# A change to a kernel

A Trainium2 kernel in raw Bass. Each change is traced through the code before it is run; then its result is given, and at the end why.

## The inputs

From the reference program:

~~~python
D_MODEL = 1024
BATCH = 1
SEQ = 256
DEPTH = 1
D_MIX = D_MODEL
D_ATT = D_MIX // 2
ATT_HEAD_DIM = 64
ATT_HEADS = D_ATT // ATT_HEAD_DIM
D_MLSTM = D_MIX - D_ATT
MLSTM_HEADS = 4
MLSTM_HEAD_DIM = D_MLSTM // MLSTM_HEADS
IN_WIDTH = 3 * D_ATT + 4 * D_MLSTM + 2 * MLSTM_HEADS
MOBA_BLOCK = 256
MOBA_TOPK = 3
MOBA_Q_CHUNK = 32
ROPE_THETA = 10000.0
MLSTM_CHUNK = 128
CONV_WIDTH = 4
N_GROUPS = 4
EXPERTS_PER_GROUP = 8
N_EXPERTS = N_GROUPS * EXPERTS_PER_GROUP
TOP_K_EXPERTS = 2
D_EXPERT = 512
MOE_BLOCK_ROWS = 256
NORM_EPS = 1e-6
NEG_INF = -1e30
DEPTH_2 = 2
N_MEM = 256
EPS = 1e-6
SEQ_WIDTH = 2 * D_MODEL
XA_HEADS = 4
XA_HEAD_DIM = D_MODEL // XA_HEADS
XA_WIDTH = XA_HEADS * XA_HEAD_DIM
MIX_WIDTH = SEQ_WIDTH + XA_WIDTH
GLA_HEADS = 4
GLA_DK = (D_MODEL // 2) // GLA_HEADS
GLA_DV = SEQ_WIDTH // GLA_HEADS
GLA_RANK = 16
GLA_TAU = 16.0
GLA_CHUNK = 64
S5_GROUP = 16
S5_GROUPS = SEQ_WIDTH // S5_GROUP
S5_STATE = 64
S5_CHUNK = 128
S5_DT_MIN = 1e-3
S5_DT_MAX = 1e-1
def setup_inputs(seed=0):
    out = dict(first_inputs(seed))
    for name, value in second_inputs(seed + 1).items():
        if name != "x":
            out[name + "_2"] = value
    return out
def setup_inputs(seed=0):
    import zlib
    import numpy as np
    out = dict(_drawn_inputs(seed))
    spreads = {}
    factors = {'norm1_g': 5.428,
     'conv_b': 8.0,
     'attn_out_g': 7.101,
     'mlstm_out_g': 8.0,
     'norm2_g': 3.912,
     'b_rg': 8.0,
     'b_re': 7.808,
     'norm_w_2': 3.109,
     'mem_norm_w_2': 8.0,
     'gla_gate_bias_2': 2.916,
     'gla_out_norm_w_2': 6.811,
     's5_lam_re_2': 200.0,
     's5_b_glu_2': 64.0,
     'final_norm_w_2': 22.489,
     's5_lam_im_2': 25.304,
     's5_log_step_2': 27.68,
     's5_b_re_2': 35.664,
     's5_b_im_2': 35.544,
     's5_c_re_2': 35.08,
     's5_c_im_2': 35.136}
    for name, (base, spread) in spreads.items():
        noise = np.random.default_rng([zlib.crc32(name.encode()), seed]).standard_normal(out[name].shape)
        drawn = base * np.exp(spread * noise) if base else spread * noise
        out[name] = jnp.asarray(drawn.astype(out[name].dtype))
    for name, factor in factors.items():
        out[name] = (out[name] * factor).astype(out[name].dtype)
    return out
~~~

## The kernel

This version passes the check below. Parts that the changes do not touch are left out, as marked.

~~~python
from contextlib import ExitStack
import numpy as np
import concourse.bass as bass
from concourse import mybir
F32 = mybir.dt.float32
F32R = mybir.dt.float32r
BF16 = mybir.dt.bfloat16
I32 = mybir.dt.int32
U32 = mybir.dt.uint32
ALU = mybir.AluOpType
ACT = mybir.ActivationFunctionType
AX = mybir.AxisListType.X
P = 128
TOK = 256
TT = TOK // P
# ... lines 16 to 44 left out
CONSTS, N_CONST = layout(("ident", 128), ("iota64", 2 * SLOTS), ("chunk_tri", 128), ("chunk_suffix", 128),
# ... lines 46 to 62 left out
class Core:
    def __init__(self, nc, ctx, dram):
# ... lines 65 to 75 left out
        self.ps = ctx.enter_context(nc.psum_tensor("ps", [P, 8, 512], F32))
# ... lines 77 to 80 left out
    def sb(self, name, shape, dt=F32, ctx=None):
        return (ctx or self.ctx).enter_context(self.nc.sbuf_tensor(name, shape, dt))
# ... lines 83 to 91 left out
    def c(self, name):
        if name in MIX_CONSTS:
            a, b = MIX_CONSTS[name]
            return self.mix_const[:, a:b]
        a, b = CONSTS[name]
        return self.const[:, a:b]
# ... lines 98 to 137 left out
def turn(k, pe, src, nf, dst, turned):
    for f in range(nf):
        for t in range(TT):
            last = pe.transpose(dst[:, f, t * P:(t + 1) * P], src[:, t, f * P:(f + 1) * P], k.c("ident"))
        last.then_inc(turned, 1)
# ... lines 143 to 183 left out
        return self.piece_done, sum(self.tile(q) is None for q, _o in self.pieces[:self.at[p] + 1])
# ... lines 185 to 199 left out
def ada_tile(k, banks, pe, m, crep):
# ... lines 201 to 205 left out
    for i in range(2):
        for j in range(4):
            last = pe.matmul(bank[32 * j:32 * j + 32, :], crep[:, 2 * j + i, :], w[:, 2 * j + i, :],
                             start=(i == 0), stop=(i == 1), skip_group_check=True)
# ... lines 210 to 216 left out
        last = pe.matmul(banks.bank(p)[:, f:f + 1], part[:, f * P:(f + 1) * P], k.c("quarters")[:, 0:1],
                         start=True, stop=True)
# ... lines 219 to 224 left out
def stage_mix(k, a):
    nc, d = k.nc, k.dram
    with ExitStack() as ctx:
        sb = lambda n, s, dt=F32: k.sb(n, s, dt, ctx=ctx)
# ... lines 229 to 237 left out
        hs, hr, den = sb("head_ss", [P, TT, 12]), sb("head_rstd", [P, TT, 12]), sb("den", [P, TT, 4, 1])
# ... lines 239 to 278 left out
        qT = lambda h, t: qk_mT[:, h, 3 + t * P:3 + (t + 1) * P]
        kT = lambda h, t: qk_mT[:, 4 + h, 3 + t * P:3 + (t + 1) * P]
        with nc.Block() as block:
# ... lines 282 to 305 left out
            def _(pe):
# ... lines 307 to 320 left out
                for kk in range(KD):
                    for g in range(2):
                        last = pe.matmul(banks.bank("GT")[32 * g:32 * g + 4, 0:TOK], w_gate[:, kk, 4 * g:4 * g + 4],
                                         k.hT[:, kk, :], start=(kk == 0), stop=(kk == KD - 1), skip_group_check=True)
# ... lines 325 to 333 left out
                for t in range(TT):
                    last = pe.transpose(k.ps[:, 4, t * P:(t + 1) * P], q4[:, t * P:(t + 1) * P], k.c("ident"))
# ... lines 336 to 352 left out
                def turn_p(hp):
# ... lines 354 to 356 left out
                    for h in range(2):
                        for kt in range(2):
                            for t in range(TT):
                                last = pe.transpose(tps[:, h, kt, t * P:(t + 1) * P],
                                                    scores[:, hp % 2, h, t, kt * P:(kt + 1) * P], k.c("ident"))
# ... lines 362 to 402 left out
                for h in range(4):
                    for t in range(TT):
                        last = pe.matmul(sps[:, h, t * P:(t + 1) * P], kT(h, t), qT(h, t), start=True, stop=True)
                last.then_inc(s_raw, 1)
                pe.wait_ge(ops_out, 1)
                for h in range(4):
                    last = pe.transpose(k.ps[:, 4, h * P:(h + 1) * P], kT(h, 0), k.c("ident"))
# ... lines 410 to 426 left out
                for h in range(4):
                    last = pe.matmul(quarter(4, h), qT(h, 1), cst[:, h, :], start=True, stop=True)
                last.then_inc(inter_done, 1)
                ada_tile(k, banks, pe, 8, crep)
                def turn_mix(i):
                    pe.wait_ge(mix_ready, i + 1)
                    for f in range(4):
                        for t in range(TT):
                            last = pe.transpose(fm(4, 2)[:, f, t * P:(t + 1) * P],
                                                mix[:, t, (4 * i + f) * P:(4 * i + f + 1) * P], k.c("ident"))
                    last.then_inc(mix_turned, 1)
                def out_half(i):
                    pe.wait_ge(mixT_ready, i + 1)
                    for n in range(N_OUT):
                        k.wait_tile(pe, TILE_OF[f"O{n}"])
                        w = k.slot(TILE_OF[f"O{n}"])
                        for t in range(TT):
                            for kk in range(4 * i, 4 * i + 4):
                                last = pe.matmul(k.ps[:, 2 * n + t, :], mixT[:, kk, t * P:(t + 1) * P], w[:, kk, :],
                                                 start=(kk == 0), stop=(kk == KD - 1), skip_group_check=True)
# ... lines 447 to 541 left out
            def _(pool):
# ... lines 543 to 547 left out
                for i, (heads, width) in enumerate(((slice(0, 8), 64), (slice(8, 12), 128))):
                    pool.wait_ge(squares, i + 1)
                    pool.tensor_scalar(hr[:, :, heads], hs[:, :, heads], 1.0 / width, EPS, ALU.mult, ALU.add)
# ... lines 551 to 556 left out
            def _(dve):
# ... lines 558 to 694 left out
                def head_norm(i, c, width, heads, gain):
                    dve.tensor_tensor(sq[:, :, c:c + 512], mix[:, :, c:c + 512], mix[:, :, c:c + 512], ALU.mult)
                    dve.drain()
                    for t in range(TT):
                        last = dve.tensor_reduce(hs[:, t, heads], sq[:, t, c:c + 512].rearrange("p (h e) -> p h e", e=width),
# ... lines 700 to 798 left out
def stage_route(k, a):
    with ExitStack() as ctx:
        sb = lambda name, s, dt=F32: k.sb(name, s, dt, ctx=ctx)
# ... lines 802 to 817 left out
        (router_in, norm_f_in, summed, rstd_ready, scaled, turned, h_ready, logits, gap_ready, exp_done, chosen_ready, ranked,
         h_turned, part_ready, rest_ready) = (k.sem(n) for n in names)
        with k.nc.Block() as block:
# ... lines 821 to 841 left out
            def _(pe):
# ... lines 843 to 851 left out
                turn(k, pe, xn, KD, tps, turned)
# ... lines 853 to 862 left out
                for t in range(TT):
                    for f in range(KD):
                        last = pe.transpose(k.ps[:, 2 * t + f // 4, (f % 4) * P:(f % 4 + 1) * P],
                                            k.hT[:, f, t * P:(t + 1) * P], k.c("ident"))
# ... lines 867 to 909 left out
            def _(dve):
# ... lines 911 to 917 left out
                dve.wait_ge(turned, KD)
# ... lines 919 to 999 left out
def stage_experts(k, a):
    S2, HALF = 2 * SLOTS, TILE // 2
    with ExitStack() as ctx:
        sb = lambda name, s, dt=F32: k.sb(name, s, dt, ctx=ctx)
# ... lines 1004 to 1022 left out
        with k.nc.Block() as block:
# ... lines 1024 to 1045 left out
            def _(pe):
# ... lines 1047 to 1054 left out
                def turn_selection(b):
                    for t in range(TT):
                        last = pe.transpose(selT_ps[:, t * P:(t + 1) * P], selw[:, b, t, :], k.c("ident"))
                    last.then_inc(selT_done, 1)
                def scatter(b, t, start=False, stop=False):
                    for n, rows in ((0, lower), (1, upper)):
                        last = pe.matmul(acc[:, t, n, :], selT[rows, b, t * P:(t + 1) * P], y[rows, :],
                                         start=start, stop=stop, skip_group_check=True)
                    return last
                pe.sem_inc(done, DONE0)
# ... lines 1065 to 1069 left out
                pe.sem_inc(selT_done, 1)
                with pe.Fori(0, n_pass) as p:
                    with pe.Fori(0, N_EXP // 2) as i:
                        for b in range(2):
# ... lines 1074 to 1094 left out
                            pe.sem_inc(turn_begun, 1)
                            for f in range(4):
                                last = pe.transpose(actT_ps[:, f, :], act_s[:, f * P:(f + 1) * P],
                                                    k.c("ident")[0:SLOTS, 0:SLOTS])
# ... lines 1099 to 1130 left out
            def _(dve):
# ... lines 1132 to 1142 left out
                dve.sem_inc(zeroed, 1)
                dve.sem_inc(y_ready, 1)
                dve.sem_inc(act_ready, 1)
# ... lines 1146 to 1164 left out
def stage_first_end(k, a):
    with ExitStack() as ctx:
# ... lines 1167 to 1169 left out
        x_ready, summed, rstd_ready, x_normed, scaled, turned = (
            k.sem(s) for s in ("moe_added", "end_summed", "end_rstd_ready", "x_normed", "end_scaled", "end_turned"))
        tps = k.ps[:, 0:4, :].rearrange("p b (f t) -> p (b f) t", f=2)
        with k.nc.Block() as block:
            @block.vector
            def _(dve):
# ... lines 1176 to 1188 left out
                for f in range(KD):
                    dve.wait_ge(turned, 2 * (f // 2) + 2)
# ... lines 1191 to 1203 left out
            def _(pe):
                pe.wait_ge(scaled, TT)
                turn(k, pe, xn, KD, tps, turned)
def first_block(k, a):
    with ExitStack() as ctx:
        rows = k.hold_rows(("b_g1", "b_g2"), ctx)
        a |= {
            "logits": k.sb("logits", [P, TT, 36], ctx=ctx),
            "comb": k.sb("comb", [P, TT, N_EXP + 1], ctx=ctx),
            "rank": k.sb("rank", [P, TT, N_EXP + 1], ctx=ctx),
            "passes": k.sb("passes", [P, 1], I32, ctx=ctx),
            "crep": k.sb("crep", [P, KD, 32], ctx=ctx), "part": k.sb("ada_part", [P, 512], ctx=ctx),
            "expert_landed": [[[k.sem(f"expert_landed_{b}_{j}_{h}") for h in range(2)] for j in range(RING)] for b in range(2)],
            "gate_rows_in": rows,
        }
        with ExitStack() as mixing:
            k.mix_const = k.sb("mix_const", [P, N_MIX_CONST], ctx=mixing)
            stage_mix(k, a)
        a["ring2"] = k.sb("ring2", [P, RING, TILE], ctx=ctx)
        a["h2"] = k.sb("h2", [P, TT, 3, D], BF16, ctx=ctx)
        a["norm_f"] = k.sb("norm_f", [P, D], ctx=ctx)
        stage_route(k, a)
        a["moe"] = k.hT[:].rearrange("p f n -> p (f n)").rearrange("p (t d) -> p t d", t=TT)
        stage_experts(k, a)
        stage_first_end(k, a)
OUT_ORDER = {"gla": ((0, 0), (0, 1), (1, 0), (0, 2), (1, 1), (1, 2)), "s5": ((0, 2), (0, 0), (0, 1), (1, 2), (1, 0), (1, 1))}
class OutProjection:
    def __init__(self, k, name, first, zT, base, ctx, sq=None):
        self.k, self.first, self.zT, self.base, self.order = k, first, zT, base, OUT_ORDER[name]
        self.half_done = k.sem(f"{name}_out_half_done")
        self.added = k.sem(f"{name}_out_added")
        self.summed = k.sem(f"{name}_out_squared")
        self.sq = k.sb(f"{name}_out_sq", [P, 512], ctx=ctx) if sq is None else sq
        self.ss = k.sb(f"{name}_out_ss", [P, TT, 2], ctx=ctx)
        self.rstd = k.sb(f"{name}_out_rstd", [P, TT], ctx=ctx)
        self.rstd_ready = k.sem(f"{name}_out_rstd_ready")
    def bank(self, n, t):
        return self.k.ps[:, self.base + 2 * n + t, :]
    def ends(self, i):
        n = self.order[i][0]
        return all(m != n for m, _kb in self.order[i + 1:])
    def pe_tile(self, pe, i):
        k, (n, kb) = self.k, self.order[i]
        first = all(m != n for m, _kb in self.order[:i])
        k.wait_tile(pe, self.first + i)
        w = k.slot(self.first + i)
        for t in range(TT):
            for kk in range(KD):
                last = pe.matmul(self.bank(n, t), self.zT[:, 8 * kb + kk, t * P:(t + 1) * P], w[:, kk, :],
                                 start=(first and kk == 0), stop=(self.ends(i) and kk == KD - 1), skip_group_check=True)
            if self.ends(i) and t == 0:
                last.then_inc(self.half_done, 1)
        last.then_inc(k.tile_done, 1)
    def dve_add(self, dve, n):
        k = self.k
        for t in range(TT):
            if t == 0:
                dve.wait_ge(self.half_done, n + 1)
            else:
                dve.wait_ge(k.tile_done, self.first + max(i for i in range(6) if self.order[i][0] == n) + 1)
            x = k.x[:, t, n * 512:(n + 1) * 512]
            dve.tensor_tensor(x, x, self.bank(n, t), ALU.add).then_inc(self.added, 1)
    def act_squares(self, act, n):
        for t in range(TT):
            act.wait_ge(self.added, 2 * n + t + 1)
            act.activation(self.sq[:], self.k.x[:, t, n * 512:(n + 1) * 512], ACT.Square,
                           accum_out=self.ss[:, t, n:n + 1]).then_inc(self.summed, 1)
            act.drain()
    def pool_rstd(self, pool):
        pool.wait_ge(self.summed, 4)
        pool.tensor_tensor(out=self.rstd[:], in0=self.ss[:, :, 0], in1=self.ss[:, :, 1], op=ALU.add)
        pool.drain()
        rsqrt_mean(self.k, pool, self.rstd[:], self.rstd[:], D).then_inc(self.rstd_ready, 1)
def stage_gla_layer(k, a):
    with ExitStack() as ctx:
        sb = lambda n, s: k.sb(n, s, ctx=ctx)
        w_rank, w_up, rT = sb("w_rank", [P, KD, 16]), sb("w_up", [16, 512]), sb("rT", [16, TOK])
        rows = k.hold_rows(("gla_bias", "gla_out_g"), ctx)
        xqT, kmT, vm = sb("gla_xqT", [P, 8, TOK]), a["kmT"], a["vm"]
        qk, v, qT, kT = sb("gla_qk", [P, TT, 1024]), sb("gla_v", [P, TT, 2048]), sb("qT", [P, 4, TOK]), sb("kT", [P, 4, TOK])
# ... lines 1284 to 1289 stand in the diff
        p = v[:, 0, :].rearrange("p (i m) -> p i m", i=8)
        pT = v[:, 1, :].rearrange("p (h m t) -> p h m t", h=4, m=2)
        lr, li, ls, th, red, redc, t1, t2, ar, ai = (sb(f"s5_{x}", [P, 64]) for x in (
            "lam_re", "lam_im", "log_step", "th", "red", "redc", "t1", "t2", "ar", "ai"))
        ab, ab_T = sb("s5_ab", [P, 2, 64]), sb("s5_ab_rows_sb", [P, P])
        xn, zT = qk, a["zT"]
        out = OutProjection(k, "gla", T_GLA_OUT, zT, 0, ctx, sq=junk)
        names = ("low_rank_in", "gla_half_done", "half_out_dve", "half_out_act", "r_done", "rT_ready", "g_pre", "g_abs_ready",
                 "g_log_ready", "g_ready", "cum_done", "decay_exp_done", "decayed", "gla_turned", "gla_qkT_ready", "att_done",
                 "att_ready", "state_update_done", "state_ready", "o_tile_out", "o_ready", "o_copied", "o_summed",
                 "o_rstd_ready", "o_normed", "o_turned", "gla_z_ready", "xa0_scored", "xa0_max_ready", "xa0_exp_done",
                 "xa0_p_ready", "xa0_turned", "xa0_pT_ready", "xa0_out_done")
        (low_in, half_done, out_dve, out_act, r_done, rT_ready, g_pre, abs_ready, log_ready, g_ready, cum_done, exp_done,
         dec_ready, turned, qkT_ready, att_done, att_ready, upd_done, state_ready, tile_out, o_ready, o_copied, summed,
         rstd_ready, o_normed, o_turned, z_ready, scored, max_ready, xa_exp_done, p_ready, p_turned, pT_ready,
         xa_out) = (k.sem(n) for n in names)
        lam_in, dt_ready, args_ready, trig_ready, ab_ready, ab_turned, ab_copied, ab_out, s5_scaled, s5_turned = (
            k.sem(x) for x in ("lam_in", "dt_ready", "s5_args_ready", "s5_trig_ready", "s5_ab_ready", "s5_ab_turned",
                               "s5_ab_copied", "s5_ab_out", "s5_norm_scaled", "s5_norm_turned"))
        two = lambda b: k.ps[:, b:b + 2, :]
        fm = lambda x: x.rearrange("p b (f t) -> p (b f) t", f=2)
        lo, hi = k.ps[:, 0:4, :], k.ps[:, 4:8, :]
        s_ps = hi.rearrange("p h (t m) -> p (h t) m", t=2)
        t_ps = hi.rearrange("p h (m t) -> p h m t", m=2)
        kinds = ["tm"] * 6 + ["fm"] * 8
        dsts = [qk[:, :, m * 512:(m + 1) * 512] for m in range(2)] + [v[:, :, m * 512:(m + 1) * 512] for m in range(4)]
        dsts += [zT[:, 4 * m:4 * m + 4, :] for m in range(6)] + [xqT[:, 4 * m:4 * m + 4, :] for m in range(2)]
        DVE_HALVES, Z_HALVES, HALVES = 4, range(12, 24), 28
        def half_bank(i):
            bank = k.ps[:, 6 + i % 2, :]
            return bank if kinds[i // 2] == "tm" else bank.rearrange("p (f t) -> p f t", f=2)
        def half_dst(i):
            d, h = dsts[i // 2], i % 2
            return d[:, h, :] if kinds[i // 2] == "tm" else d[:, 2 * h:2 * h + 2, :]
# ... lines 1324 to 1329 stand in the diff
                sp.dma_start(w_rank[:], k.dram["w_rank"]).then_inc(low_in, 16)
                sp.dma_start(w_up[:], k.dram["w_up"]).then_inc(low_in, 16)
                sp.dma_start(*rows).then_inc(low_in, 16)
                for dst, name in ((lr, "lam_re_s"), (li, "lam_im_s"), (ls, "log_step_s")):
                    sp.dma_start(dst[:], k.dram[name]).then_inc(lam_in, 16)
                stream(k, sp, T_GLA, T_S5)
                sp.wait_ge(ab_out, 16)
            @block.tensor
            def _(pe):
                def half(i):
                    m, h = T_GLA + i // 2, i % 2
                    if h == 0:
                        k.wait_tile(pe, m)
                    if i >= 2:
                        pe.wait_ge(out_dve if i - 2 < DVE_HALVES else out_act,
                                   i - 1 if i - 2 < DVE_HALVES else i - 1 - DVE_HALVES)
                    w, bank = k.slot(m), half_bank(i)
                    if kinds[i // 2] == "tm":
                        for kk in range(KD):
                            last = pe.matmul(bank, k.hT[:, kk, h * P:(h + 1) * P], w[:, kk, :],
                                             start=(kk == 0), stop=(kk == KD - 1))
                    else:
                        for f in range(2):
                            for kk in range(KD):
                                last = pe.matmul(bank[:, f, :], w[:, kk, (2 * h + f) * P:(2 * h + f + 1) * P],
                                                 k.hT[:, kk, :], start=(kk == 0), stop=(kk == KD - 1))
                    last.then_inc(k.tile_done if h else half_done, 1)
                def intra(t):
# ... lines 1358 to 1376 stand in the diff
                    last = pe.matmul(k.ps[0:16, 2, 0:TOK], w_rank[:, kk, :], k.hT[:, kk, :],
                                     start=(kk == 0), stop=(kk == KD - 1))
                last.then_inc(r_done, 1)
                half(1)
                pe.wait_ge(rT_ready, 1)
                for t in range(TT):
                    last = pe.matmul(k.ps[:, t, :], rT[:, t * P:(t + 1) * P], w_up[:], start=True, stop=True)
                last.then_inc(g_pre, 1)
                half(2)
                half(3)
                half(4)
                pe.wait_ge(g_ready, 1)
                for t in range(TT):
                    pe.matmul(k.ps[:, 2 + t, :], k.c("chunk_tri"), g[:, t, :], start=True, stop=True)
                    pe.matmul(k.ps[:, 4 + t, :], k.c("chunk_suffix"), g[:, t, :], start=True, stop=True)
                    for h in range(4):
                        i = 2 * (4 * t + h)
                        last = pe.matmul(k.ps[:, 0, i:i + 2], g[:, t, h * P:(h + 1) * P], k.c("chunk_ind"),
                                         start=True, stop=True)
                last.then_inc(cum_done, 1)
                half(5)
                half(6)
                half(7)
# ... lines 1400 to 1405 stand in the diff
                    for t in range(TT):
# ... lines 1407 to 1430 stand in the diff
                    pe.wait_ge(o_normed, 1)
                    if r:
                        pe.wait_ge(z_ready, 1)
                    turn(k, pe, v[:, :, r * 1024:(r + 1) * 1024], KD, fm(lo), o_turned)
                    half(22 + r)
                for i in range(24, HALVES):
                    half(i)
                pe.wait_ge(out_act, HALVES - DVE_HALVES)
                for h in range(4):
                    for t in range(TT):
                        for c in range(2):
                            last = pe.matmul(s_ps[:, 2 * h + t, :], xqT[:, 2 * h + c, t * P:(t + 1) * P],
                                             kmT[:, 2 * h + c, :], start=(c == 0), stop=(c == 1))
                last.then_inc(scored, 1)
                pe.wait_ge(z_ready, 2)
                out.pe_tile(pe, 0)
                pe.wait_ge(p_ready, 1)
                for h in range(4):
                    for m in range(2):
                        for t in range(TT):
                            last = pe.transpose(t_ps[:, h, m, t * P:(t + 1) * P], p[:, 2 * h + t, m * P:(m + 1) * P],
                                                k.c("ident"))
                last.then_inc(p_turned, 1)
                out.pe_tile(pe, 1)
                pe.wait_ge(pT_ready, 1)
                for f in range(8):
                    for m in range(2):
                        last = pe.matmul(fm(hi)[:, f, :], vm[:, m, f * P:(f + 1) * P], pT[:, f // 2, m, :],
                                         start=(m == 0), stop=(m == 1))
                last.then_inc(xa_out, 1)
                out.pe_tile(pe, 2)
                pe.wait_ge(z_ready, 3)
                out.pe_tile(pe, 3)
                pe.wait_ge(ab_ready, 1)
                pe.transpose(k.ps[:, 4, 0:P], ab[:].rearrange("p c n -> p (c n)"), k.c("ident")).then_inc(ab_turned, 1)
                out.pe_tile(pe, 4)
                out.pe_tile(pe, 5)
                pe.wait_ge(ab_copied, 1)
                pe.wait_ge(s5_scaled, TT)
                turn(k, pe, xn, KD, fm(hi), s5_turned)
            @block.scalar
            def _(act):
                def take(i):
                    wait_half(act, i)
                    act.activation(half_dst(i), half_bank(i), ACT.Silu if i in Z_HALVES else ACT.Copy).then_inc(out_act, 1)
                act.wait_ge(abs_ready, 1)
                act.activation(lg, lg, ACT.Exp, scale=-1.0)
                act.drain()
                act.activation(lg, lg, ACT.Ln, bias=1.0).then_inc(log_ready, 1)
                take(4)
                act.wait_ge(cum_done, 1)
                act.activation(eq[:], two(2), ACT.Exp)
                act.activation(ek[:], two(2), ACT.Exp, scale=-1.0)
                act.activation(lg, two(4), ACT.Exp)
                act.activation(decay[:], k.ps[:, 0, 0:16], ACT.Exp).then_inc(exp_done, 1)
                for i in range(5, 16):
                    take(i)
                act.wait_ge(o_copied, 1)
                for t in range(TT):
                    for h in range(4):
                        i = 4 * t + h
                        act.activation(junk[:], v[:, t, h * 512:(h + 1) * 512], ACT.Square,
                                       accum_out=ss[:, i:i + 1]).then_inc(summed, 1)
                        act.drain()
                for i in range(16, HALVES):
                    take(i)
                act.wait_ge(max_ready, 1)
                for i in range(8):
                    last = act.activation(p[:, i, :], s_ps[:, i, :], ACT.Exp, bias=mx[:, i:i + 1], scale=1.0 / 16.0,
                                          accum_out=rs[:, i:i + 1])
                last.then_inc(xa_exp_done, 1)
                act.wait_ge(lam_in, 48)
                act.activation(ls[:], ls[:], ACT.Exp).then_inc(dt_ready, 1)
                act.wait_ge(args_ready, 1)
                act.activation(a["decay"][:], a["decay"][:], ACT.Exp)
                act.activation(ai[:], red[:], ACT.Sin)
                act.activation(ar[:], redc[:], ACT.Sin).then_inc(trig_ready, 1)
                act.wait_ge(ab_turned, 1)
                act.activation(ab_T[:], k.ps[:, 4, 0:P], ACT.Copy).then_inc(ab_copied, 1)
                act.wait_ge(ab_copied, 1)
                act.dma_start(k.dram["s5_ab_rows"].rearrange("c n p -> (c n) p"), ab_T[:]).then_inc(ab_out, 16)
                for n in range(2):
                    out.act_squares(act, n)
            @block.gpsimd
            def _(pool):
                pool.wait_ge(summed, 8)
                rsqrt_mean(k, pool, rstd[:], ss[:], 512).then_inc(rstd_ready, 1)
                out.pool_rstd(pool)
            @block.vector
            def _(dve):
                def take(i):
                    wait_half(dve, i)
                    dve.tensor_copy(half_dst(i), half_bank(i)).then_inc(out_dve, 1)
                dve.memset(a["half_pi"][:], float(np.pi / 2))
                take(0)
                dve.wait_ge(r_done, 1)
                dve.tensor_copy(rT[:], k.ps[0:16, 2, 0:TOK]).then_inc(rT_ready, 1)
                take(1)
                dve.wait_ge(g_pre, 1)
                dve.tensor_tensor(g, two(0), bc(k.row("gla_bias"), 1, TT), ALU.add)
                dve.drain()
                dve.scalar_tensor_tensor(out=lg, in0=g, scalar=-1.0, in1=g, op0=ALU.mult, op1=ALU.max).then_inc(abs_ready, 1)
                take(2)
                dve.wait_ge(log_ready, 1)
                dve.scalar_tensor_tensor(out=g, in0=g, scalar=0.0, in1=lg, op0=ALU.min, op1=ALU.subtract)
                dve.drain()
                dve.tensor_scalar(g, g, 1.0 / 16.0, None, ALU.mult).then_inc(g_ready, 1)
                take(3)
                dve.drain()
                dve.wait_ge(exp_done, 1)
                dve.scalar_tensor_tensor(out=q, in0=q, scalar=128 ** -0.5, in1=eq[:], op0=ALU.mult, op1=ALU.mult)
                dve.tensor_tensor(ek[:], key, ek[:], ALU.mult)
# ... lines 1543 to 1571 stand in the diff
                for t in range(TT):
                    for h in range(4):
                        o = v[:, t, h * 512:(h + 1) * 512]
                        i = 4 * t + h
                        last = dve.scalar_tensor_tensor(out=o, in0=o, scalar=rstd[:, i:i + 1], in1=k.row("gla_out_g"),
                                                        op0=ALU.mult, op1=ALU.mult)
                last.then_inc(o_normed, 1)
                for r in range(2):
                    dve.wait_ge(o_turned, KD * (r + 1))
                    dve.wait_ge(out_act, 16 + 4 * r - DVE_HALVES)
                    z = zT[:, 8 * r:8 * r + 8, :]
                    dve.tensor_tensor(z, z, fm(lo), ALU.mult).then_inc(z_ready, 1)
                dve.wait_ge(scored, 1)
                dve.tensor_reduce(mx[:], s_ps[:], AX, ALU.max)
                dve.drain()
                dve.tensor_scalar(mx[:], mx[:], -1.0 / 16.0, None, ALU.mult).then_inc(max_ready, 1)
                dve.wait_ge(xa_exp_done, 1)
                dve.reciprocal(rs[:], rs[:])
                dve.drain()
                for i in range(8):
                    last = dve.tensor_scalar(p[:, i, :], p[:, i, :], rs[:, i:i + 1], None, ALU.mult)
                last.then_inc(p_ready, 1)
                dve.wait_ge(p_turned, 1)
                dve.tensor_copy(pT, t_ps).then_inc(pT_ready, 1)
                dve.wait_ge(xa_out, 1)
                z = zT[:, 16:24, :]
                dve.tensor_tensor(z, z, fm(hi), ALU.mult).then_inc(z_ready, 1)
                dve.wait_ge(dt_ready, 1)
                dve.tensor_tensor(a["decay"][:], lr[:], ls[:], ALU.mult)
                dve.tensor_tensor(th[:], li[:], ls[:], ALU.mult)
                dve.drain()
                range_reduce(dve, red[:], t1[:], th[:])
                dve.drain()
                dve.tensor_scalar(a["turns"][:], red[:], 1.0 / TWO_PI, None, ALU.mult)
                quarter_turn(dve, redc[:], t1[:], red[:]).then_inc(args_ready, 1)
                dve.wait_ge(trig_ready, 1)
                dve.tensor_tensor(ab[:, 0, :], ar[:], a["decay"][:], ALU.mult)
                dve.tensor_tensor(ab[:, 1, :], ai[:], a["decay"][:], ALU.mult)
                dve.tensor_tensor(t1[:], lr[:], lr[:], ALU.mult)
                dve.tensor_tensor(t2[:], li[:], li[:], ALU.mult)
                dve.drain()
                dve.sem_inc(ab_ready, 1)
                dve.tensor_tensor(a["decay"][:], a["decay"][:], a["decay"][:], ALU.mult)
                dve.tensor_scalar(ar[:], ab[:, 0, :], -1.0, None, ALU.add)
                dve.tensor_tensor(t1[:], t1[:], t2[:], ALU.add)
                dve.drain()
                dve.reciprocal(t1[:], t1[:])
                dve.tensor_tensor(th[:], ar[:], lr[:], ALU.mult)
                dve.tensor_tensor(red[:], ab[:, 1, :], li[:], ALU.mult)
                dve.tensor_tensor(redc[:], ab[:, 1, :], lr[:], ALU.mult)
                dve.tensor_tensor(t2[:], ar[:], li[:], ALU.mult)
                dve.drain()
                dve.tensor_tensor(th[:], th[:], red[:], ALU.add)
                dve.tensor_tensor(redc[:], redc[:], t2[:], ALU.subtract)
                dve.drain()
                pairs = lambda x: x.rearrange("p (q j) -> p q j", j=4)
                coef_re, coef_im = a["coef"][:, 0], a["coef"][:, 1]
                dve.tensor_tensor(coef_re[:, :, 0, :], pairs(th[:]), pairs(t1[:]), ALU.mult)
                dve.tensor_tensor(coef_im[:, :, 0, :], pairs(redc[:]), pairs(t1[:]), ALU.mult)
                dve.drain()
                dve.tensor_tensor(pairs(th[:]), coef_re[:, :, 0, :], pairs(ab[:, 0, :]), ALU.mult)
                dve.tensor_tensor(pairs(t2[:]), coef_im[:, :, 0, :], pairs(ab[:, 1, :]), ALU.mult)
                dve.tensor_tensor(pairs(red[:]), coef_re[:, :, 0, :], pairs(ab[:, 1, :]), ALU.mult)
                dve.tensor_tensor(pairs(redc[:]), coef_im[:, :, 0, :], pairs(ab[:, 0, :]), ALU.mult)
                dve.drain()
                dve.tensor_tensor(coef_re[:, :, 1, :], pairs(th[:]), pairs(t2[:]), ALU.subtract)
                dve.tensor_tensor(coef_im[:, :, 1, :], pairs(red[:]), pairs(redc[:]), ALU.add)
                dve.drain()
                dve.tensor_scalar(a["coef"][:, 2:4], a["coef"][:, 0:2], -1.0, None, ALU.mult)
                for n in range(2):
                    out.dve_add(dve, n)
                dve.drain()
                dve.wait_ge(out.rstd_ready, 1)
                for t in range(TT):
                    dve.tensor_scalar(xn[:, t, :], k.x[:, t, :], out.rstd[:, t:t + 1], None, ALU.mult).then_inc(s5_scaled, 1)
                gain = k.col("norm_w_2", 8, KD)
                for f in range(KD):
                    dve.wait_ge(s5_turned, 2 * (f // 2) + 2)
                    dve.tensor_scalar(k.hT[:, f, :], fm(hi)[:, f, :], gain[:, f:f + 1], None, ALU.mult)
def stage_s5_scan(k, a):
    with ExitStack() as ctx:
        sb = lambda name, s: k.sb(name, s, ctx=ctx)
        S = TOK // 2
# ... lines 1655 to 1678 left out
        with k.nc.Block() as block:
# ... lines 1680 to 1730 left out
            def _(pe):
                def half(i):
                    m, h = T_S5 + i // 2, i % 2
                    if h == 0:
                        k.wait_tile(pe, m)
                    if i >= 2:
                        pe.wait_ge(half_out, i - 1)
                    w, out = k.slot(m), half_bank(i)
                    for kk in range(KD):
                        if i >= 28:
                            last = pe.matmul(out, k.memT[:, kk, h * P:(h + 1) * P], w[:, kk, :],
                                             start=(kk == 0), stop=(kk == KD - 1))
                    if i < 28:
                        rhs = k.hT if i < 24 else k.memT
                        for f in range(2):
                            for kk in range(KD):
                                last = pe.matmul(out[:, f, :], w[:, kk, (2 * h + f) * P:(2 * h + f + 1) * P],
                                                 rhs[:, kk, :], start=(kk == 0), stop=(kk == KD - 1))
                    last.then_inc(k.tile_done if h else half_done, 1)
                def bu(q):
# ... lines 1751 to 1755 left out
                    for c in range(2):
                        for e, w in enumerate((ab, b_fm[:, q % 2])):
                            for j in range(4):
                                rows = slice(32 * j, 32 * j + 32)
                                last = pe.matmul(k.ps[:, j, c * S:(c + 1) * S], w[rows, c, :], u_of(q)[rows, e, :],
                                                 start=(e == 0), stop=(e == 1), skip_group_check=True)
                    last.then_inc(bu_done, 1)
                def skip_product(q):
# ... lines 1764 to 1767 left out
                    for c in range(2):
                        last = pe.matmul(k.ps[:, 4 + q % 2, 2 * S:3 * S], b_sm[:, q % 2, c, :],
                                         cb[:, q % 2, c, 0].rearrange("p j g -> p (j g)"), start=(c == 0), stop=(c == 1),
                                         skip_group_check=True)
                    last.then_inc(skip_done, 1)
                def y(q):
# ... lines 1774 to 1776 left out
                    pe.matmul(out[:, 0:S], skip[:], u_of(q)[:, 0, :], start=True, stop=False, skip_group_check=True)
                    for c, x in enumerate((x_re, x_im)):
                        for e in range(2):
                            for j in range(4):
                                last = pe.matmul(out[32 * j:32 * j + 32, e * S:(e + 1) * S], cb[:, q % 2, c, 1 - e, j, :],
                                                 x[:, j, e:e + S], start=False, stop=(c == 1), skip_group_check=True)
# ... lines 1783 to 1833 left out
            def _(dve):
# ... lines 1835 to 1861 left out
                for q in range(N):
# ... lines 1863 to 1877 left out
                    for j in range(4):
                        d = a["decay"][:, 4 * q + j:4 * q + j + 1].broadcast_to([P, S])
# ... lines 1880 to 1889 left out
                    dve.sem_inc(table_used, 1)
# ... lines 1891 to 1896 left out
def stage_s5_out(k, a, out_dram):
    with ExitStack() as ctx:
        sb = lambda name, s: k.sb(name, s, ctx=ctx)
# ... lines 1900 to 1904 left out
        (scored, max_ready, exp_done, p_ready, turned, pT_ready, out_done, y_gelu, z_silu, sig_ready, z_ready,
# ... lines 1906 to 1913 left out
        with k.nc.Block() as block:
# ... lines 1915 to 1924 left out
            def _(pe):
                def glu(n):
# ... lines 1927 to 1929 left out
                    for r in range(2):
# ... lines 1931 to 1935 left out
                        for f in range(4):
                            for kk in range(KD):
                                last = pe.matmul(o[:, f, :], w[:, kk, f * P:(f + 1) * P], uT[:, 8 * r + kk, :],
                                                 start=(r == 0 and kk == 0 and f % 2 == 0), stop=(r == 1 and kk == KD - 1),
                                                 skip_group_check=True)
# ... lines 1941 to 1949 left out
                for h in range(4):
                    for m in range(2):
                        for t in range(TT):
                            last = pe.transpose(t_ps[:, h, m, t * P:(t + 1) * P], p[:, 2 * h + t, m * P:(m + 1) * P],
                                                k.c("ident"))
                last.then_inc(turned, 1)
# ... lines 1956 to 1994 left out
            def _(dve):
# ... lines 1996 to 2008 left out
                dve.wait_ge(turned, 1)
                dve.tensor_copy(pT[:], t_ps[:]).then_inc(pT_ready, 1)
                dve.drain()
                def gate(n):
# ... lines 2013 to 2016 left out
                    dve.sem_inc(sig_used, 1)
# ... lines 2018 to 2035 left out
def tail(k, mem, out):
    with ExitStack() as ctx:
        a = {"zT": k.sb("zT", [P, 24, TOK], ctx=ctx), **mem}
        for n in ("decay", "turns"):
# ... lines 2040 to 2054 left out
def constants():
# ... lines 2056 to 2061 left out
    put("ident", np.eye(P))
# ... lines 2063 to 2082 left out
def s5_arrays(g):
    lam_re, lam_im, step = g["s5_lam_re_2"][0], g["s5_lam_im_2"][0], g["s5_log_step_2"][0]
    def state(v):
# ... lines 2086 to 2096 left out
    return {
        "lam_re_s": state(lam_re), "lam_im_s": state(lam_im),
        "log_step_s": state(np.broadcast_to(step[:, None], (P, 64))),
# ... lines 2100 to 2170 left out
~~~

## The check

Each version is built for the chip and then run in the instruction-level simulator with its race detector on. The run must end, and the outputs must be finite and agree with the reference within bounds. A version can fail by a data race, a semaphore race, a deadlock, NaN or inf, wrong values, a read of memory that it has not written, or a refusal by the build. The simulator fills memory that was never written with NaN and refuses most reads of bytes that still belong to an earlier tile. The race detector takes semaphore waits and drains, with what follows from them, as order. Queue order serves between TensorE's matmuls and transposes, except in the row-tile case below; on another engine it does not order a compute instruction's write after an earlier compute instruction's read, whatever the distance. It also counts as data races, when nothing orders them, two engines on one PSUM bank and 32-partition quadrant, reads included; two matmuls from different row tiles of one tiling mode into one bank and quadrant; and two Pool instructions in which different Q7 cores both read or both write the same 16 partitions, the cores being counted from each operand's start partition. A wait on an engine's compute instruction covers its earlier compute instructions. Most reads of SBUF or PSUM bytes last written under another tensor's name are refused, padding included.

## Change 1, to the kernel above

~~~diff
--- before.py
+++ after.py
@@ -1284,6 +1284,7 @@
         state, eq, ek = sb("gate_state", [P, 4, 512]), sb("exp_q", [P, TT, 512]), sb("exp_k", [P, TT, 512])
         g, lg = state[:, 0:2, :], state[:, 2:4, :]
         att = eq[:].rearrange("p t n -> p (t n)").rearrange("p (i n) -> p i n", i=8)
+        endT = sb("k_end_turned", [P, 4, TT, 64])
         decay, ss, rstd, junk = sb("decay", [P, 16]), sb("o_ss", [P, 8]), sb("o_rstd", [P, 8]), sb("o_sq", [P, 512])
         q, key = qk[:, :, 0:512], qk[:, :, 512:1024]
         mx, rs = sb("xa0_mx", [P, 8]), sb("xa0_rs", [P, 8])
@@ -1324,6 +1325,9 @@
         def wait_half(engine, i):
             engine.wait_ge(k.tile_done if i % 2 else half_done, T_GLA + i // 2 + 1 if i % 2 else i // 2 + 1)
         rows_of = lambda c: slice(64 * c, 64 * c + 64)
+        state_ps = lambda h: two((4, 0, 2, 4)[h])
+        endT_ps = k.ps[:, 4, :].rearrange("p (h t s) -> p h t s", h=4, t=TT)
+        cross_ps = k.ps[0:64, 0, :].rearrange("p (i s) -> p i s", i=8)
         with k.nc.Block() as block:
             @block.sync
             def _(sp):
@@ -1358,19 +1362,18 @@
                     for h in range(4):
                         pe.matmul(lo[:, h, :], att[:, 2 * h + t, :], v[:, t, h * 512:(h + 1) * 512],
                                   start=True, stop=False, skip_group_check=True)
-                def inter(t, c, stop):
+                def inter(t):
                     for h in range(4):
-                        pe.wait_ge(state_ready, 4 * (2 * t + c - 1) + h + 1)
-                        last = pe.matmul(lo[rows_of(c), h, :], qT[:, h, t * P + 64 * c:t * P + 64 * c + 64],
-                                         state[:, h, :], start=False, stop=stop, skip_group_check=True)
+                        last = pe.matmul(lo[:, h, :], qT[:, h, t * P:(t + 1) * P], state[:, h, :],
+                                         start=False, stop=True, skip_group_check=True)
                     return last
-                def update(t, c, hs):
-                    for h in hs:
-                        i = 4 * (2 * t + c) + h
-                        if i >= 2:
-                            pe.wait_ge(state_ready, i - 1)
-                        pe.matmul(k.ps[:, 4 + h % 2, :], key[rows_of(c), t, h * P:(h + 1) * P],
-                                  v[rows_of(c), t, h * 512:(h + 1) * 512], start=True, stop=True).then_inc(upd_done, 1)
+                def update(t, h):
+                    if h == 3:
+                        pe.wait_ge(state_ready, 1)
+                    for c in range(2):
+                        last = pe.matmul(state_ps(h)[:, c, :], key[rows_of(c), t, h * P:(h + 1) * P],
+                                         v[rows_of(c), t, h * 512:(h + 1) * 512], start=True, stop=True)
+                    last.then_inc(upd_done, 1)
                 half(0)
                 pe.wait_ge(low_in, 48)
                 for kk in range(KD):
@@ -1400,6 +1403,10 @@
                 pe.wait_ge(dec_ready, 1)
                 turn(k, pe, q, 4, fm(two(0)), turned)
                 turn(k, pe, ek, 4, fm(two(2)), turned)
+                for h in range(4):
+                    for t in range(TT):
+                        last = pe.transpose(endT_ps[:, h, t, :], key[0:64, t, h * P:(h + 1) * P], k.c("ident")[0:64, 0:64])
+                last.then_inc(turned, 1)
                 half(8)
                 pe.wait_ge(qkT_ready, 1)
                 for h in range(4):
@@ -1407,24 +1414,26 @@
                         s = slice(t * P, (t + 1) * P)
                         last = pe.matmul(k.ps[:, 4 + h // 2, 256 * (h % 2) + t * P:256 * (h % 2) + (t + 1) * P],
                                          kT[:, h, s], qT[:, h, s], start=True, stop=True)
+                for h in range(4):
+                    for t in range(TT):
+                        last = pe.matmul(cross_ps[:, 2 * h + t, :], endT[:, h, t, :], qT[:, h, t * P + 64:(t + 1) * P],
+                                         start=True, stop=True)
                 last.then_inc(att_done, 1)
                 for i in range(9, 12):
                     half(i)
                 pe.wait_ge(att_ready, 1)
                 pe.wait_ge(out_act, 12 - DVE_HALVES)
+                for h in range(4):
+                    update(0, h)
+                half(12)
+                pe.wait_ge(state_ready, 4)
                 intra(0)
-                update(0, 0, range(4))
-                half(12)
-                inter(0, 1, True)
-                update(0, 1, range(4))
                 pe.sem_inc(o_ready, 1)
                 half(13)
                 pe.wait_ge(tile_out, 1)
                 intra(1)
-                inter(1, 0, False)
-                update(1, 0, range(4))
+                inter(1).then_inc(o_ready, 1)
                 half(14)
-                inter(1, 1, True).then_inc(o_ready, 1)
                 for i in range(15, 22):
                     half(i)
                 for r in range(2):
@@ -1543,29 +1552,29 @@
                 dve.drain()
                 dve.tensor_tensor(key, key, lg, ALU.mult).then_inc(dec_ready, 1)
                 dve.memset(att, 0.0)
-                dve.wait_ge(turned, 8)
+                dve.wait_ge(turned, 9)
                 dve.tensor_copy(qT[:], fm(two(0)))
+                dve.tensor_copy(endT[:], endT_ps)
                 dve.tensor_copy(kT[:], fm(two(2))).then_inc(qkT_ready, 1)
                 dve.drain()
                 dve.wait_ge(att_done, 1)
                 dve.copy_predicated(att, bc(k.c("chunk_tri"), 1, 8).bitcast(U32),
-                                    k.ps[:, 4:6, :].rearrange("p b (i t) -> p (b i) t", i=4)).then_inc(att_ready, 1)
-                for t, c in ((0, 0), (0, 1), (1, 0)):
-                    for h in range(4):
-                        i = 2 * t + c
-                        ups = k.ps[:, 4 + h % 2, :]
-                        dve.wait_ge(upd_done, 4 * i + h + 1)
-                        if i == 0:
-                            ins = dve.tensor_copy(state[:, h, :], ups)
-                        else:
-                            j = 2 * (4 * t + h) + c
-                            ins = dve.scalar_tensor_tensor(out=state[:, h, :], in0=state[:, h, :], scalar=decay[:, j:j + 1],
-                                                           in1=ups, op0=ALU.mult, op1=ALU.add)
-                        ins.then_inc(state_ready, 1)
+                                    k.ps[:, 4:6, :].rearrange("p b (i t) -> p (b i) t", i=4))
+                dve.tensor_copy(att[0:64, :, 64:128], cross_ps)
+                for h in range(4):
+                    last = dve.tensor_scalar(qT[:, h, 192:256], qT[:, h, 192:256], decay[:, 2 * (4 + h):2 * (4 + h) + 1], None,
+                                             ALU.mult)
+                last.then_inc(att_ready, 1)
+                for h in range(5):
+                    if h < 4:
+                        dve.wait_ge(upd_done, h + 1)
+                        dve.tensor_scalar(state[:, h, :], state_ps(h)[:, 0, :], decay[:, 2 * h + 1:2 * h + 2], None, ALU.mult)
+                    if h:
+                        dve.tensor_tensor(state[:, h - 1, :], state[:, h - 1, :], state_ps(h - 1)[:, 1, :], ALU.add
+                                          ).then_inc(state_ready, 1)
                     dve.drain()
-                    if (t, c) == (0, 1):
-                        dve.wait_ge(o_ready, 1)
-                        dve.tensor_copy(v[:, 0, :].rearrange("p (h e) -> p h e", h=4), lo).then_inc(tile_out, 1)
+                dve.wait_ge(o_ready, 1)
+                dve.tensor_copy(v[:, 0, :].rearrange("p (h e) -> p h e", h=4), lo).then_inc(tile_out, 1)
                 dve.wait_ge(o_ready, 2)
                 dve.tensor_copy(v[:, 1, :].rearrange("p (h e) -> p h e", h=4), lo).then_inc(o_copied, 1)
                 dve.wait_ge(rstd_ready, 1)
~~~

### Trace

Step 1, the hunks in order.
- Hunk 1: new SBUF tensor `endT`, [P, 4, 2, 64] fp32, 2048 bytes per partition.
- Hunk 2: `state_ps(h)` gives bank pairs 4-5, 0-1, 2-3, 4-5. `endT_ps` is all of bank 4; `cross_ps` is bank 0, partitions 0-63.
- Hunk 3: `inter(t)` covers 128 query rows; `update(t, h)` makes two matmuls into two banks, with one `upd_done` per head and a `state_ready` wait only at h == 3.
- Hunk 4: eight transposes of `key[0:64]` into bank 4, with one more `turned`.
- Hunk 5: eight cross matmuls into bank 0. The order becomes four updates, `half(12)`, `state_ready` 4, `intra(0)`, `pe.sem_inc(o_ready, 1)`, later `intra(1)` and `inter(1)`.
- Hunk 6: DVE waits `turned` 9, copies `endT`, copies `cross_ps` into `att`, scales part of `qT`, and builds `state` in a five-trip loop. The `o_ready` wait stands after that loop.

Step 2, the endT path. `turn` increments once per f, so 4 + 4 + 1 = 9, which matches `dve.wait_ge(turned, 9)`. Was bank 4 free? Its earlier contents, the suffix sums, were read by `act.activation(lg, two(4), ACT.Exp)` before `exp_done`; DVE waits for that before `dec_ready`, and PE waits `dec_ready`. The transpose takes [64, 128] with a 64 by 64 identity and yields [128, 64], and 4*2*64 = 512 fp32 fill one bank. The `endT` copy precedes the copy carrying `qkT_ready`, so that wait covers it. Both the scores in banks 4-5 and the later read of `endT` come behind it.

Step 3, cross scores. The output is [64 keys, 64 queries] at i = 2h + t, 8*64 = 512 columns in bank 0. DVE's read of `two(0)` came before `qkT_ready`, so the bank is free. Arithmetic: `key` carries the decay to the end of chunk 0 and `q` the decay from the start of chunk 1; their product is the weight between the two chunks. `att_done` now sits on the last cross matmul and covers the scores too. This part computes the intended values.

Step 4, DVE after `att_done`. The first instruction is `dve.copy_predicated(att, ...)`, whose output pattern is all of `att`, partitions 0-127, i 0-7, columns 0-127. Right behind it stands `dve.tensor_copy(att[0:64, :, 64:128], cross_ps)`. Does anything order these two writes? No drain and no wait lies between them, and queue order on DVE is not among the detector's orders for this. The mask is zero in that corner, so the data written may be disjoint, but the access patterns overlap. Whether masked-off elements are recorded as written is not shown. This is a probable write-after-write race. The surrounding code drains between repeated writes of `junk` on the scalar engine, where no value is reused.

Step 5, the `qT` scaling. Columns 192-255 are tile 1, chunk 1, scaled by `decay` at 2*(4+h), which is (t=1, c=0). PE's score reads of `qT` end before `att_done`; the earlier DVE write of `qT` is followed by a drain. `att_ready` on the last scaling guards `inter(1)`. Closed.

Step 6, updates. h=0 writes banks 4 (rows 0-63) and 5 (rows 64-127); h=1 banks 0 and 1; h=2 banks 2 and 3. Row tile 0 always uses the even bank and row tile 64 the odd one, so no two row tiles share a bank. `att_ready` covers the DVE reads of banks 0, 4 and 5. h=3 reuses 4-5 after `state_ready` 1, which is incremented by the add for head 0, behind both of that head's PSUM reads.

Step 7, the state loop. Trip 0: wait `upd_done` 1, scale state 0, drain. Trip 1: wait 2, scale state 1, add state 0 (`state_ready` 1), drain. Trip 3: wait 4; PE could issue update 3 after trip 1, so there is no cycle. Trip 4 adds state 3, giving `state_ready` 4. Each add is separated from its scale by a drain. `decay` at 2h+1 is (t=0, c=1), as the recurrence needs.

Step 8, the first output tile. PE runs
`pe.wait_ge(state_ready, 4)`, `intra(0)`, `pe.sem_inc(o_ready, 1)`.
The increment hangs on no matmul. The Trainium skill's PSUM page states that a sequencer-only increment waits for earlier instructions to be dispatched, not completed, so it is no completion signal. What ordered it before? In the old code `inter(0, 1, True)` was followed by `update(0, 1, range(4))`, each with `.then_inc(upd_done, 1)`; DVE waited for `upd_done` 5 to 8 before it waited for `o_ready`. Completion of those updates covers all earlier matmuls, including those of the output. The bare increment needed to carry nothing.

Step 9, the same place after the change. The last `upd_done` is 4, from `update(0, 3)`, which is before `intra(0)`. DVE's next lines are `dve.wait_ge(o_ready, 1)` and `dve.tensor_copy(v[:, 0, :]..., lo)`. With `o_ready` raised at dispatch, DVE may read banks 0-3, all four quadrants, while the four `intra(0)` matmuls write them. The same copy also overwrites `v[:, 0, :]`, which those matmuls read as their moving operand. No semaphore or drain orders either pair, since `intra` attaches no increment. That is a data race in PSUM and in SBUF.

Step 10, the second tile. `inter(1).then_inc(o_ready, 1)` is on a matmul and comes after `tile_out`, so `o_ready` 2 covers `intra(1)`. The two increments of `o_ready` are kept apart by that wait, so no semaphore race. `half(12)` to `half(15)` stay in banks 6 and 7.

Step 11, weighing. No cycle of waits, illegal operand or unwritten read appeared; 2 KiB of extra SBUF is small and the total cannot be formed. Two unordered pairs remain. The overlapping `att` writes come first in the program; the `intra(0)` pair rests on a stated rule and on the removed `upd_done` 5 to 8 waits. Both are data races, so the forecast is that the race detector reports one, at `att` or at `lo`.

Verdict before the run: it fails with a data race (chance of passing: 6 in 100).

### Result

The version failed with a data race.

~~~text
RaceCondition: Single-core race (core 0)
WRITE(exp_q) without proper synchronization with prior op WRITE(exp_q) which is DVE instruction #484, but this WRITE is only synchronized with DVE instructions through #483.
Prior Instruction I-3187 : DVE CopyPredicated wait:S[att_done]>=1 out=[dt.float32@exp_q_set:[[1024, 128], [1, 1024]]] in=[dt.uint32@const_set+256:[[1173, 128], [0, 8], [1, 128]], dt.float32@ps_set+2048:[[4096, 128], [1, 1024]]] 
Current Instruction I-3188 : DVE TensorCopy out=[dt.float32@exp_q_set+64:[[1024, 64], [128, 8], [1, 64]]] in=[dt.float32@ps_set:[[4096, 64], [1, 512]]] 
~~~

## Trying a fix

Step 4 found it: I-3187, CopyPredicated, #484, writes all of `exp_q`; I-3188 overwrites 64 partitions of it, ordered only through #483. A drain must separate them. Step 9's bare `o_ready` increment has the same lack of order and needs a completing matmul.

~~~diff
--- before.py
+++ after.py
@@ -1361,6 +1361,7 @@
                 def intra(t):
                     for h in range(4):
-                        pe.matmul(lo[:, h, :], att[:, 2 * h + t, :], v[:, t, h * 512:(h + 1) * 512],
-                                  start=True, stop=False, skip_group_check=True)
+                        last = pe.matmul(lo[:, h, :], att[:, 2 * h + t, :], v[:, t, h * 512:(h + 1) * 512],
+                                         start=True, stop=(t == 0), skip_group_check=True)
+                    return last
                 def inter(t):
                     for h in range(4):
@@ -1428,6 +1429,5 @@
                 half(12)
                 pe.wait_ge(state_ready, 4)
-                intra(0)
-                pe.sem_inc(o_ready, 1)
+                intra(0).then_inc(o_ready, 1)
                 half(13)
                 pe.wait_ge(tile_out, 1)
@@ -1561,4 +1561,5 @@
                 dve.copy_predicated(att, bc(k.c("chunk_tri"), 1, 8).bitcast(U32),
                                     k.ps[:, 4:6, :].rearrange("p b (i t) -> p (b i) t", i=4))
+                dve.drain()
                 dve.tensor_copy(att[0:64, :, 64:128], cross_ps)
                 for h in range(4):
~~~

The drain orders the two writes of `att`. The increment on the last matmul of `intra(0)` covers all four heads before DVE reads `lo` and overwrites `v[:, 0, :]`; the count of `o_ready` stays 2. The stop flag only marks `intra(0)` as the end of tile 0, and tile 1 gets its stop flag in `inter(1)`. No new wait can form a cycle. A fault hidden behind the first, in values or in left-out lines, remains the main risk. Chance of passing: 88 in 100.

The patched version passed the check.

The patched version passed, which confirms that the drain orders the two writes of `att`. The patch removes that fault and leaves the rest of the change in place. The try says that a drain must separate the writes; a DVE wait on an increment attached to the predicated copy would order them too. The drain could also stand behind the `qT` scalings, if the `cross_ps` copy and `att_ready` moved behind it. The increment on `intra(0)` and the `stop=(t == 0)` flag are not proven alone, and the patched version was not run on a chip.

## Why change 1 failed

The check decides the case: on an engine other than TensorE only waits and drains order two writes, and the message counts the predicated copy's whole output pattern as written. Before the change that copy was the only writer of `att` after the memset, and `dve.drain()` parted those two.

Chip harm is unclear (not run): the lines filling `chunk_tri` are left out, and if its mask is zero in that corner, no selected element is shared.

The trace in hindsight. Step 4 decided it. Its doubt whether masked-off elements count as written is settled, since the message lists all 1024 columns; its zero corner still rests on left-out lines. Recounted: `turned` 4 + 4 + 1 = 9, `upd_done` 4 after the change against waits 5 to 8 before it, 512 columns each for `endT_ps` and `cross_ps`. The second fault, of steps 8 and 9, was not reported by the message and not run alone; the code and the Trainium skill's PSUM page support it.

To carry over. When a change adds a write on an engine other than TensorE into a buffer that an earlier instruction of the same engine has written, compare the full output patterns, ignoring the mask of a predicated copy, and look for a drain or a semaphore wait that orders them. When it removes matmuls whose increments were waited on, check what a bare `sem_inc` after the remaining matmuls still relies on.
